# A change to a kernel

A Trainium2 kernel in Tile. Each change is traced through the code before it is run; then its result is given, and at the end why.

## The inputs

From the reference program:

~~~python
D_MODEL = 1024
BATCH = 1
SEQ = 512
DEPTH = 2
N_MIXERS = 2
DN_HEADS = 8
DN_HEAD_DIM = 128
DN_INNER = DN_HEADS * DN_HEAD_DIM
DN_CONV = 4
DN_CHUNK = 64
DN_IN_COLS = 4 * DN_INNER + 2 * DN_HEADS
CV_WIDTH = 31
MEM_LEN = 256
XA_HEADS = 4
XA_HEAD_DIM = D_MODEL // XA_HEADS
D_FF = 4 * D_MODEL
N_DN_LAYERS = (DEPTH + 1) // 2
N_CV_LAYERS = DEPTH // 2
RMS_EPS = 1e-6
LN_EPS = 1e-5
kernel_name = "hybrid_deltanet_conformer_xattn_trunk"
_drawn_inputs = setup_inputs
def setup_inputs(seed: int = 0) -> dict:
    key = jax.random.key(seed)
    ks = jax.random.split(key, 32)
    f32 = jnp.float32
    def nrm(k, shape, scale):
        return jax.random.normal(k, shape, f32) * scale
    def gain(k, shape):
        return 1.0 + 0.02 * jax.random.normal(k, shape, f32)
    dt = jax.random.uniform(ks[6], (N_DN_LAYERS, DN_HEADS), f32, 1e-3, 1e-1)
    return {
        "x": jax.random.normal(ks[0], (BATCH, SEQ, D_MODEL), f32),
        "mem": jax.random.normal(ks[1], (BATCH, MEM_LEN, D_MODEL), f32),
        "dn_norm": gain(ks[2], (N_DN_LAYERS, D_MODEL)),
        "dn_w_in": nrm(ks[3], (N_DN_LAYERS, D_MODEL, DN_IN_COLS), D_MODEL ** -0.5),
        "dn_w_conv": nrm(ks[4], (N_DN_LAYERS, DN_CONV, 3 * DN_INNER), DN_CONV ** -0.5),
        "dn_a_log": jnp.log(jax.random.uniform(ks[5], (N_DN_LAYERS, DN_HEADS), f32, 1.0, 16.0)),
        "dn_dt_bias": dt + jnp.log(-jnp.expm1(-dt)),
        "dn_out_norm": gain(ks[7], (N_DN_LAYERS, DN_HEAD_DIM)),
        "dn_w_out": nrm(ks[8], (N_DN_LAYERS, DN_INNER, D_MODEL), DN_INNER ** -0.5),
        "cv_norm": gain(ks[9], (N_CV_LAYERS, D_MODEL)),
        "cv_w_pw1": nrm(ks[10], (N_CV_LAYERS, D_MODEL, 2 * D_MODEL), D_MODEL ** -0.5),
        "cv_b_pw1": nrm(ks[11], (N_CV_LAYERS, 2 * D_MODEL), 0.02),
        "cv_w_dw": nrm(ks[12], (N_CV_LAYERS, CV_WIDTH, D_MODEL), CV_WIDTH ** -0.5),
        "cv_b_dw": nrm(ks[13], (N_CV_LAYERS, D_MODEL), 0.02),
        "cv_ln_g": gain(ks[14], (N_CV_LAYERS, D_MODEL)),
        "cv_ln_b": nrm(ks[15], (N_CV_LAYERS, D_MODEL), 0.02),
        "cv_w_pw2": nrm(ks[16], (N_CV_LAYERS, D_MODEL, D_MODEL), D_MODEL ** -0.5),
        "cv_b_pw2": nrm(ks[17], (N_CV_LAYERS, D_MODEL), 0.02),
        "xa_norm": gain(ks[18], (DEPTH, D_MODEL)),
        "xa_mem_norm": gain(ks[19], (DEPTH, D_MODEL)),
        "xa_w_q": nrm(ks[20], (DEPTH, D_MODEL, D_MODEL), D_MODEL ** -0.5),
        "xa_w_kv": nrm(ks[21], (DEPTH, D_MODEL, 2 * D_MODEL), D_MODEL ** -0.5),
        "xa_w_o": nrm(ks[22], (DEPTH, D_MODEL, D_MODEL), D_MODEL ** -0.5),
        "mlp_norm": gain(ks[23], (DEPTH, D_MODEL)),
        "mlp_w_up": nrm(ks[24], (DEPTH, D_MODEL, D_FF), D_MODEL ** -0.5),
        "mlp_w_down": nrm(ks[25], (DEPTH, D_FF, D_MODEL), D_FF ** -0.5),
        "final_norm": gain(ks[26], (D_MODEL,)),
    }
def setup_inputs(seed=0):
    import zlib
    import numpy as np
    out = dict(_drawn_inputs(seed))
    spreads = {}
    factors = {'dn_norm': 2.832,
     'dn_out_norm': 4.828,
     'cv_norm': 7.231,
     'cv_b_pw1': 7.209,
     'cv_b_dw': 3.95,
     'cv_ln_g': 6.89,
     'cv_ln_b': 7.95,
     'cv_b_pw2': 4.931,
     'xa_norm': 8.0,
     'xa_mem_norm': 8.0,
     'final_norm': 2.812}
    for name, (base, spread) in spreads.items():
        noise = np.random.default_rng([zlib.crc32(name.encode()), seed]).standard_normal(out[name].shape)
        drawn = base * np.exp(spread * noise) if base else spread * noise
        out[name] = __import__('jax').numpy.asarray(drawn.astype(out[name].dtype))
    for name, factor in factors.items():
        out[name] = (out[name] * factor).astype(out[name].dtype)
    return out
~~~

## The kernel

This version passes the check below. Parts that the changes do not touch are left out, as marked.

~~~python
from contextlib import ExitStack, nullcontext
import concourse.bass as bass
import concourse.tile as tile
from concourse import mybir
from concourse.masks import make_identity
from concourse._compat import with_exitstack
F32 = mybir.dt.float32
F32R = mybir.dt.float32r
AF = mybir.ActivationFunctionType
ALU = mybir.AluOpType
AX = mybir.AxisListType
P = 128
# ... lines 13 to 19 left out
OFF = {n: 8 * i for i, n in enumerate(_VECS)}
# ... lines 21 to 31 left out
def tile_trunk(ctx, tc, xT, memT, x_d, mem_d, prm_d, adt_d, bdw_d, tap_d, fin_d, w_ab, w_kq, w_v, w_z, w_dno, w_pw1, w_pw2,
# ... lines 33 to 45 left out
    def slot(dt=F32, s="u", shape=(P, NT)):
        return up.tile(list(shape), dt, tag="u", name=nm(s))
    def psum(s="ps"):
        return psp.tile([P, NT], F32, tag="ps", name=nm(s))
# ... lines 50 to 66 left out
    def c4(t):
        return t.rearrange("p (c i) -> p c i", c=4)
# ... lines 69 to 157 left out
    for kind, gq in DN_ORDER:
# ... lines 159 to 179 left out
    ws = {"next": 0, "split": 0, "load": 1, "raw": {0: raw0}, "hl": {}}
    def raw_tile(s="raw"):
        return wp.tile([P, 1024], F32, tag="raw", name=nm(s), bufs=RAWB)
    def wload():
        u = ws["load"]
        ws["load"] += 1
# ... lines 186 to 190 left out
        ws["raw"][u] = raw
# ... lines 192 to 194 left out
    def wsplit():
        u = ws["split"]
        ws["split"] += 1
        while ws["load"] <= need[u]:
            wload()
        (kind, i, *j), hf = order[u]
        raw = combos7(i, j[0], hf) if kind == "dn7" else ws["raw"].pop(need[u])
        h = wp.tile([P, 1024], F32R, tag="wh", name=nm("wh"), bufs=NW)
        lo = wp.tile([P, 1024], F32R, tag="wl", name=nm("wl"), bufs=NW)
        first = ws.pop("mg", None) if u != 4 else ws["rb"]
        with tc.issue_after(first.ins) if first else nullcontext():
            ins = [act.copy(h, raw)]
# ... lines 207 to 210 left out
        if not gp:
            ws["ins"] = ins[1]
        if u < 4:
            tc.keep_in_program_order(ins[1])
        ws["hl"][u] = (h, lo)
        if kind == "dn7":
            after7(i, j[0], hf)
    def wnext(key, hf):
        i = ws["next"]
        assert order[i] == (key, hf), (order[i], key, hf)
        while ws["load"] <= need[min(i + NRAW + 1 + 2 * (order[i][0][0] in ("up", "dn7")), len(order) - 1)]:
            wload()
        while ws["split"] < min(i + (NW if i > 2 else (1, 2, 2)[i]), len(order)):
            wsplit()
        ws["next"] += 1
        return ws["hl"].pop(i)
    T7 = {}
    def combos7(layer, g, u):
# ... lines 229 to 231 left out
        t = ws["raw"].pop(need[u + base7[layer, g]])
# ... lines 233 to 241 left out
        pe.matmul(ps, wh, xh, start=first, stop=False)
        pe.matmul(ps, wh, xl, start=False, stop=False)
        pe.matmul(ps, wl, xh, start=False, stop=last)
    def wk(w, k):
        c = slice(k * P, (k + 1) * P)
        return w[0][:, c], w[1][:, c]
    def proj(w, xs, ps, k0=0, k1=KT, inside=None):
# ... lines 249 to 259 left out
    def proj_moving(w, hf, q, xs, pss, cs_=None):
        for c, ps in enumerate(pss):
            if cs_ is not None and c not in cs_:
                continue
            cs = slice(c * P, (c + 1) * P)
            for kk in range(2):
                k = q * 4 + hf * 2 + kk
                xh, xl = xs[k]
                s = slice(kk * 512, (kk + 1) * 512)
# ... lines 269 to 271 left out
    def split(src, s):
        h = slot(F32R, s + "h")
        act.copy(h, src)
# ... lines 275 to 278 left out
    def run(mains, sides):
        last = max(int(k[0]) for k in sides) + 1
        for i in range(max(len(mains), last)):
            low = ws.get("ins")
# ... lines 283 to 294 left out
        def at(self, i, rank, f, *a):
            self.setdefault((i, rank), []).append(lambda: f(*a))
# ... lines 297 to 301 left out
    class Norm:
# ... lines 303 to 307 left out
        def parts(self, t, h, pin=lambda i: i):
            xh = slot(F32R, "xh")
            pin(act.activation(xh, h, AF.Copy, scale=pc(self.g, t)))
# ... lines 311 to 330 left out
        def stat(self):
# ... lines 332 to 335 left out
            act.activation(sd, ps, AF.Sqrt, bias=eps_rms, scale=1.0 / 1024)
            self.rb = slot(s="rb")
            dve.reciprocal(self.rb, sd)
        def stat_tok(self, ss):
            sd = small(4, "sd")
            tc.keep_in_program_order(act.activation(sd, ss, AF.Sqrt, bias=eps_rms, scale=1.0 / 1024))
            self.tok = small(4, "rstd")
            dve.reciprocal(self.tok, sd)
        def spread(self):
# ... lines 345 to 347 left out
            ws["rb"] = act.copy(self.rb, ps2)
            tc.keep_in_program_order(ws["rb"])
# ... lines 350 to 353 left out
    class DeltaNet:
        def __init__(self, norm):
# ... lines 356 to 361 left out
            for s in ("DtM", "KT", "Kt", "Ai", "QT", "BT", "U", "VT", "VB", "Z", "OG", "ps", "M"):
# ... lines 363 to 369 left out
        def gates(self):
# ... lines 371 to 388 left out
            act.activation(e1, abt[:, 0:32], AF.Exp, scale=-1.0)
# ... lines 390 to 415 left out
        def decay_const(self, gq):
            if gq == 0:
# ... lines 418 to 423 left out
                pool.tensor_copy(c4(self.R)[64:128], over_i(ind)[64:128])
            self.L[gq] = slot(F32R, "L")
            pool.tensor_copy(c4(self.L[gq])[0:64], over_i(headm[:, 4 * gq:4 * gq + 4])[0:64])
        def decay_sums(self):
# ... lines 428 to 430 left out
            act.copy(v, ps[:, 0:P])
            for a in (1, 3):
                rs = slice(32 * a, 32 * a + 32)
                tt(dve, v[rs], ps[rs, 0:P], v[rs].bitcast(F32), ALU.subtract)
            urgent.append(tt(dve, c4(self.R)[0:64], over_c(v.bitcast(F32))[0:64], over_i(ind)[0:64], ALU.mult))
        def decay_in(self, gq):
            urgent.append(stt(c4(self.L[gq])[64:128], over_c(self.V.bitcast(F32))[64:128], -1.0,
                over_i(headm[:, 4 * gq:4 * gq + 4])[64:128], ALU.mult, ALU.mult))
        def decay(self, hs):
            if 0 in hs:
# ... lines 441 to 445 left out
            for h in hs:
# ... lines 447 to 449 left out
                act.activation(dt, ps, AF.Relu, scale=-1.0)
                act.activation(dt, dt, AF.Exp, scale=-1.0)
                pool.affine_select(out=c4(dt), in_=c4(dt), pattern=[[0, 4], [1, P]], compare_op=ALU.is_ge, fill=0.0,
# ... lines 453 to 459 left out
        def conv_taps(self, raw, ti, npool):
            w = [pc("w_conv", ti * 4 + j) for j in range(4)]
            a = slot(s="cva")
            act.activation(a, raw[:, 0:512], AF.Copy, scale=w[0])
            for j in range(1, 4):
                if j <= npool:
                    b = slot(s="cvq")
                    act.activation(b, raw[:, j:j + 512], AF.Copy, scale=w[j])
# ... lines 468 to 475 left out
        def ev_k(self, h):
            self.M["k", h] = self.conv_raw(self.ps.pop(("k", h)))
        def tap_k(self, h):
            self.KT[h] = self.conv_taps(self.M.pop(("k", h)), 8 + h, CONV_K)
        def ev_q(self, h):
            self.M["q", h] = self.conv_raw(self.ps.pop(("q", h)))
        def tap_q(self, h):
            self.M["q", h] = self.conv_taps(self.M["q", h], h, CONV_Q)
        def k2(self, h):
            hc = slice(h * 4, h * 4 + 4)
# ... lines 486 to 490 left out
            psg = psum("G")
            for c in range(4):
                cs = slice(c * P, (c + 1) * P)
                pe.matmul(psg[:, cs], kT[:, cs], kT[:, cs], start=True, stop=True)
            sqk = slot(s="sqk")
            act.activation(sqk, ps, AF.Square)
            kt = slot(s="kt")
            act.copy(kt, ps)
            self.Kt[h] = kt
            bt0 = self.BT[h] = slot(s="bt")
            tt(dve, bt0, psg, self.DtM[h], ALU.mult)
            ssk = small(4)
            dve.tensor_reduce(out=ssk, in_=c4(sqk), op=ALU.add, axis=AX.X)
            ts(dve, self.sek[:, hc], ssk, EPS, ALU.add)
            rk = small(4)
            dve.reciprocal(rk, self.sek[:, hc])
            tt(dve, self.s_all[:, hc], rk, self.beta[:, hc], ALU.mult)
            tt(pool, c4(bt0), c4(bt0), over_i(self.s_all[:, hc]), ALU.mult)
        def q2(self, h):
            hc = slice(h * 4, h * 4 + 4)
            kT, qT = self.KT[h], self.M.pop(("q", h))
            ps = psum("ai")
            for c in range(4):
                cs = slice(c * P, (c + 1) * P)
                pe.matmul(ps[:, cs], kT[:, cs], qT[:, cs], start=True, stop=True)
            ai = self.DtM.pop(h)
            tt(dve, ai, ps, ai, ALU.mult)
            self.Ai[h] = ai
            self.QT[h] = qT
        def q3(self, h):
            ps, sq = psum("qt"), slot(s="sqq")
            for c in range(4):
                cs = slice(c * P, (c + 1) * P)
                pe.transpose(ps[:, cs], self.QT[h][:, cs], ident)
            for c in range(4):
                cs = slice(c * P, (c + 1) * P)
                act.activation(sq[:, cs], ps[:, cs], AF.Square, accum_out=self.ssq[:, 4 * h + c:4 * h + c + 1])
        def norm_q(self, gq):
            v = self.ssq[:, 16 * gq:16 * gq + 16]
            ts(dve, v, v, EPS, ALU.add, EPS * P, ALU.mult)
        def fs_in(self, h):
            gq, bt, n = h // 4, c4(self.BT[h]), h % 4 * 4
            if gq not in self.DB:
                self.DB[gq] = fsp.tile([P, 1024], F32, tag="fs", name=nm("DB"))
                pool.memset(self.DB[gq], 0.0)
            db = self.DB[gq].rearrange("p (i n) -> p i n", n=32)
            for b in range(4):
                bs = slice(32 * b, 32 * b + 32)
                (dve.tensor_copy if gq else act.copy)(db[bs, :, n:n + 4], bt[bs, :, bs].rearrange("p c i -> p i c"))
        def fs_begin(self, gq):
            X = fsp.tile([P, 1024], F32, tag="fs", name=nm("X"))
            pool.memset(X, 0.0)
            pool.memset(X[:, 0:1024:33], 1.0)
            FT = fsp.tile([P, 1024], F32, tag="fs", name=nm("FT"))
            dve.transpose(out=FT, in_=self.DB.pop(gq))
            self.fs[gq] = FT, X
        def fs_steps(self, gq, j0, j1):
            B3, X3 = [t.rearrange("p (i j) -> p i j", j=32) for t in self.fs[gq]]
            for j in range(j0, min(j1, 31)):
                n, w = 31 - j, j + 1
                tmp = slot(s="fst")
                t3 = tmp[:, 0:n * w].rearrange("p (i j) -> p i j", j=w)
                tt(dve, t3, B3[:, w:32, j:w].to_broadcast([P, n, w]),
                   X3[:, j:w, 0:w].to_broadcast([P, n, w]), ALU.mult)
                tt(dve, X3[:, w:32, 0:w], X3[:, w:32, 0:w], t3, ALU.subtract)
        def fs_end(self, gq):
            t = fsp.tile([P, 1024], F32, tag="fs", name=nm("UB"))
            dve.transpose(out=t, in_=self.fs[gq][-1])
            self.fs[gq] = t.rearrange("p (i n) -> p n i", n=32)
        def mg_pre(self, h):
            u0 = slot(s="u0")
            pool.memset(u0, 0.0)
            self.M[h] = u0, self.BT.pop(h)
        def mg_a(self, h):
            (u0, bt), n = self.M[h], slice(h % 4 * 4, h % 4 * 4 + 4)
            for b in range(4):
                bs = slice(32 * b, 32 * b + 32)
                (act.copy if b % 2 else dve.tensor_copy)(c4(u0)[bs, :, bs], self.fs[h // 4][bs, n, :])
            x0 = slot(s="x0")
            dve.transpose(out=x0, in_=u0)
# ... lines 571 to 577 stand in the diff
                        u0, x0, bt = self.M[hs[2 * j + i]]
                        for r in (32, 96):
                            o = r - 32 * j
                            pe.matmul(ps[o:o + 32, 2 * j + i, c, :], bt[:, c * P + r:c * P + r + 32],
                                      c4(x0)[:, c, r - 32:r], start=True, stop=True)
            for j in range(2):
                ij = slice(2 * j, 2 * j + 2)
                for r in (32, 96):
                    o = r - 32 * j
                    if r == 32:
                        self.w = act.activation(w[r:r + 32, ij], ps[o:o + 32, ij], AF.Copy, scale=-1.0)
                    else:
                        ts(dve, w[r:r + 32, ij], ps[o:o + 32, ij], -1.0, ALU.mult)
# ... lines 591 to 632 stand in the diff
        def tap_v(self, h):
            self.VT[h] = self.conv_taps(self.M.pop(("v", h)), 16 + h, CONV_V[h])
        def norm_k(self, gq):
            hs = slice(16 * gq, 16 * gq + 16)
            tt(dve, self.sdec[:, hs], self.s_all[:, hs], self.egd[:, 32 + 16 * gq:48 + 16 * gq], ALU.mult)
            for a, b in ((self.s_neg, self.s_all), (self.sdec_neg, self.sdec)):
                act.activation(a[:, hs], b[:, hs], AF.Copy, scale=-1.0)
        def root_k(self, gq):
            hs = slice(16 * gq, 16 * gq + 16)
            tc.keep_in_program_order(act.activation(self.nk[:, hs], self.sek[:, hs], AF.Sqrt))
        def v2(self, gq, c, heads=(0, 1, 2, 3)):
            if 0 in heads:
                self.ps["vt", c] = psum("vt")
            ps = self.ps["vt", c]
            for i in heads:
                pe.transpose(ps[:, i * P:(i + 1) * P], self.VT[4 * gq + i][:, c * P:(c + 1) * P], ident)
            if 3 not in heads:
                return
            vb = slot(s="vb")
            tt(dve, c4(vb), c4(ps), over_i(hcv(self.nk, gq, c)), ALU.mult)
            self.VB[gq, c] = vb
        def mm_z(self, gq, u, half):
            q, hf = u // 2, u % 2
            if u == 0 and half == 0:
                self.ps["z"] = [psum("z") for _ in range(4)]
            if half == 0:
                self.M["wz"] = wnext(("z", gq * 2 + q), hf)
            proj_moving(self.M["wz"], hf, q, self.xs, self.ps["z"], (0, 1) if half == 0 else (2, 3))
        def ev_z(self, gq):
            for c in range(4):
                z = slot(s="z")
                act.activation(z, self.ps["z"][c], AF.Silu, scale=self.tok[:, c:c + 1])
                self.Z[gq, c] = z
        def rec(self, gq, c, step):
            cs = slice(c * P, (c + 1) * P)
            hs = [(i, 4 * gq + i, slice(i * P, (i + 1) * P)) for i in range(4)]
            egl = self.egd[:, 0:32]
            M = self.M
            def egt(h):
                return self.egd[:, 64 + 4 * h + c:65 + 4 * h + c]
            if step == 0:
                r = self.VB[gq, c]
                if c > 0:
                    ps = psum("kS")
                    for i, h, isl in hs:
                        pe.matmul(ps[:, isl], self.KT[h][:, cs], self.S[gq][:, isl], start=True, stop=True)
                    r = slot(s="r")
                    for i, h, isl in hs:
                        urgent.append(stt(r[:, isl], ps[:, isl], egt(h), self.VB[gq, c][:, isl], ALU.mult, ALU.subtract))
                    if c < 3:
                        Se = slot(s="Se")
                        for i, h, isl in hs:
                            act.activation(Se[:, isl], self.S[gq][:, isl], AF.Copy, scale=egl[:, 4 * h + c:4 * h + c + 1])
                        M["Se"] = Se
                M["r"] = r
            elif step == 1:
                ps = psum("vn")
                for i, h, isl in hs:
                    pe.matmul(ps[:, isl], self.U[h][:, cs], M["r"][:, isl], start=True, stop=True)
                if c < 3:
                    M["vnd"] = vnd = slot(s="vnd")
                    urgent.append(tt(dve, c4(vnd), c4(ps), over_i(hcv(self.sdec_neg if c else self.sdec, gq, c)), ALU.mult))
                M["vn"] = vn = slot(s="vn")
                for i, h, isl in hs:
                    act.activation(vn[:, isl], ps[:, isl], AF.Copy,
                                   scale=(self.s_neg if c else self.s_all)[:, 4 * h + c:4 * h + c + 1])
            else:
                S0 = self.S[gq]
                if c < 3:
                    ps = psum("S")
                    for i, h, isl in hs:
                        pe.matmul(ps[:, isl], self.Kt[h][:, cs], M["vnd"][:, isl], start=True, stop=True)
                    S1 = slot(s="S")
                    if c == 0:
                        act.copy(S1, ps)
                    else:
                        urgent.append(tt(dve, S1, M["Se"], ps, ALU.add))
                    self.S[gq] = S1
                o = None
                if c > 0:
                    ps = psum("qS")
                    for i, h, isl in hs:
                        pe.matmul(ps[:, isl], self.QT[h][:, cs], S0[:, isl], start=True, stop=True)
                    o = slot(s="oq")
                    for i, h, isl in hs:
                        act.activation(o[:, isl], ps[:, isl], AF.Copy, scale=egt(h))
                pso = psum("o")
                for i, h, isl in hs:
                    pe.matmul(pso[:, isl], self.Ai[h][:, cs], M["vn"][:, isl], start=True, stop=True)
                M["o", gq, c] = pso, o
        def o_gate(self, gq, c):
            pso, o = self.M.pop(("o", gq, c))
# ... lines 725 to 727 left out
            if c == 0:
                self.M["ms", gq] = small(16)
            sq = slot(s="osq")
            for i in range(4):
                isl = slice(i * P, (i + 1) * P)
                act.activation(sq[:, isl], pso[:, isl], AF.Square, accum_out=self.M["ms", gq][:, 4 * c + i:4 * c + i + 1])
# ... lines 734 to 736 left out
        def o_norm(self, gq):
            me = small(16)
            stt(me.rearrange("p (c h) -> p c h", h=4), self.M.pop(("ms", gq)).rearrange("p (c h) -> p c h", h=4), 1.0 / P,
# ... lines 740 to 744 left out
            for c in range(4):
                og = c4(self.OG[gq, c])
                tt(dve if c > 2 - gq else pool, og, og, over_i(rc[:, 4 * c:4 * c + 4]), ALU.mult)
        def head_out(self, h):
            ps = psum("ogT")
            for c in range(4):
                cs = slice(c * P, (c + 1) * P)
                pe.transpose(ps[:, cs], self.OG[h // 4, c][:, (h % 4) * P:(h % 4 + 1) * P], ident)
            oh = slot(F32R, "oh")
            act.activation(oh, ps, AF.Copy, scale=pc("out_norm"))
# ... lines 755 to 773 left out
    def mem_stat():
        ss, sd = mem.pop("ss"), small(2, "msd")
        tt(dve, ss[:, 0:2], ss[:, 0:2], ss[:, 2:4], ALU.add)
        act.activation(sd, ss[:, 0:2], AF.Sqrt, bias=eps_rms, scale=1.0 / 1024)
        mem["tok"] = keepc(2, "mtok")
        dve.reciprocal(mem["tok"], sd)
    def mem_spread():
        ps = psum("mrs")
        spread_t(ps, mem["tok"], 2)
        mem["rs"] = slot(s="mrs")
        act.copy(mem["rs"][:, 0:256], ps[:, 0:256])
    def mem_gain(layer, half):
# ... lines 786 to 788 left out
        for j in (2 * half, 2 * half + 1):
# ... lines 790 to 794 left out
            for i in range(2):
                ks = slice(i * 256, (i + 1) * 256)
                src = mem["m"][j][:, ks]
                g = pc(gn, 2 * j + i)
                act.activation(mh[:, ks], src, AF.Copy, scale=g)
# ... lines 800 to 802 left out
    def kv_unit(layer, u):
# ... lines 804 to 806 left out
        if u < 8:
# ... lines 808 to 814 left out
            if hf == 1 and layer == 1:
                kh, kl = slot(F32R, "Kh"), slot(F32R, "Kl")
                act.copy(kh, mem["ps"])
# ... lines 818 to 839 left out
    def v_ev(layer, g):
        V = KV[layer][1]
        for mt in range(2):
            r, ps = mem["tok"][:, mt:mt + 1], mem["ps"][mt]
            vh, vl = slot(F32R, "Vh"), slot(F32R, "Vl")
            if layer == 1:
                act.copy(vh, ps)
                tt(dve, vl, ps, vh.bitcast(F32), ALU.subtract)
            else:
                act.activation(vh, ps, AF.Copy, scale=r)
# ... lines 850 to 855 left out
    def xattn(layer, norm, hres, nxt):
# ... lines 857 to 866 left out
        def sc(h):
            pr = []
            kh, kl = K[h]
            for tp in range(2):
                ps = psum("sc")
                mxn = small(2)
                for i in range(2):
                    t = tp * 2 + i
                    t_ = slice(t * P, (t + 1) * P)
                    o = ps[:, i * 256:(i + 1) * 256]
                    for d in range(2):
                        ks = slice(d * 256, (d + 1) * 256)
# ... lines 879 to 891 left out
                p3 = pe_.rearrange("p (t m) -> p t m", t=2)
                tt(pool, p3, p3, over_i(rs, 256), ALU.mult)
# ... lines 894 to 906 left out
        def pv(h):
            for d in range(2):
                ps = psum("pv")
                for mt in range(2):
                    vh, vl = V[mt, h // 2]
                    vs = slice((h % 2) * 256 + d * P, (h % 2) * 256 + (d + 1) * P)
# ... lines 913 to 940 left out
        w1, p1 = ow(1)
        proj(w1, outs, p1, 0, 6)
# ... lines 943 to 945 left out
        for k in (6, 7):
            proj(w0, outs, p0, k, k + 1)
            proj(w1, outs, p1, k, k + 1)
# ... lines 949 to 955 left out
    def mlp7(layer, norm, hres, nxt=None, mid=None):
# ... lines 957 to 963 left out
        def turn(i):
# ... lines 965 to 968 left out
            act.copy(a, ps)
# ... lines 970 to 978 left out
        def early(o, u0):
            tt(dve, u0[:, 256:512], u0[:, 256:512], u0[:, 0:256], ALU.subtract)
            o["11"], o["R3"] = pair(split(u0, "a"))
        def late(o, u0, u1):
            x, y, r = slot(s="s12"), slot(s="s4"), slot(F32R, "s4")
            tt(dve, x[:, 256:512], u1[:, 256:512], u0[:, 256:512], ALU.subtract)
            tt(dve, x[:, 0:256], u0[:, 0:256], x[:, 256:512], ALU.subtract)
# ... lines 986 to 988 left out
            act.copy(r[:, 0:256], y[:, 0:256])
            tt(dve, r[:, 256:512], y[:, 0:256], r[:, 0:256].bitcast(F32), ALU.subtract)
            o["S4"] = [r[:, 0:256], r[:, 256:512]]
        def dn7(g, ops):
            bank = {}
            def part(left, w, ps, c, h, opens, c0=0, c1=512):
                for kk in range(2):
                    k, s = 2 * h + kk, slice(kk * 512 + c0, kk * 512 + c1)
# ... lines 997 to 1000 left out
            def product(i):
# ... lines 1002 to 1007 left out
                if layer == 1 and (g, i) == (3, 6):
                    ws_.append(wnext(("dn7", layer, g), 13))
                    for h in range(2):
                        part(left, ws_[h], bank[key][0], 0, h, opens)
# ... lines 1012 to 1014 left out
                for c, h in todo:
                    if h == len(ws_):
                        ws_.append(wnext(("dn7", layer, g), 2 * i + 1))
                    part(left, ws_[h], bank[key][c], c, h, opens)
                    if h == 1:
                        evict(right, c, bank[key][c])
            def last_tile(left, ws_):
                cut, xs_ = (0, 320, 512), []
                for e in range(2):
                    c0, c1 = cut[e], cut[e + 1]
                    ps, x = psum("dn")[:, 0:c1 - c0], slot(s="fx")[:, 0:c1 - c0]
                    for h in range(2):
                        part(left, ws_[h], ps, 1, h, h == 0, c0, c1)
# ... lines 1028 to 1030 left out
            def into(key, c, ps, op=ALU.add):
                k = key + (c,)
                if k not in acc:
                    acc[k] = acc_tile(key)
                    act.activation(acc[k], ps, AF.Copy, scale=1.0 if op == ALU.add else -1.0)
# ... lines 1036 to 1064 left out
        def outs(tiles):
# ... lines 1066 to 1070 left out
            for k, i in enumerate(tiles):
# ... lines 1072 to 1081 left out
        def final(n, m, c):
            opens = n not in fin or fin[n][4][c] is None
            x = acc[n, m, c]
            gs = slice(512 - m * 512, 1024 - m * 512)
# ... lines 1086 to 1094 left out
            act.activation(sd[:, c:c + 1], s1[:, c:c + 1], AF.Sqrt, bias=s0[:, c:c + 1], scale=1.0 / 1024)
# ... lines 1096 to 1098 left out
            r = slice(cs[0], cs[-1] + 1)
            dve.reciprocal(rc[:, r], sd[:, r])
            for c in cs:
                y1, gs1 = ys[c]
                y = slot(s="y")
                rows = slice(n * 256 + c * P, n * 256 + c * P + P)
                act.activation(y1, y1, AF.Copy, scale=rc[:, c:c + 1])
                stt(y, acc[n, m, c], rc[:, c:c + 1], gt[0][:, gs], ALU.mult, ALU.mult)
                nc.sync.dma_start(out=yT[rows, gs1], in_=y1)
                nc.sync.dma_start(out=yT[rows, gs], in_=y)
        def close(xs_):
# ... lines 1110 to 1116 left out
            act.activation(sd[:, 1:2], s1[:, 1:2], AF.Sqrt, bias=s0[:, 1:2], scale=1.0 / 1024)
            dve.reciprocal(rc[:, 1:2], sd[:, 1:2])
            for x, c0, c1 in xs_:
                y, gs = slot(s="y")[:, 0:c1 - c0], slice(512 + c0, 512 + c1)
                stt(y, x, rc[:, 1:2], gt[0][:, gs], ALU.mult, ALU.mult)
                nc.sync.dma_start(out=yT[384:512, gs], in_=y)
            act.activation(y1, y1, AF.Copy, scale=rc[:, 1:2])
# ... lines 1124 to 1158 left out
    def conformer(norm, hres, nxt, rest):
# ... lines 1160 to 1175 left out
        def pw_ev(m):
# ... lines 1177 to 1181 left out
            if m == 0:
                x4 = c4(wp.tile([P, 544], F32, tag="cv", name=nm("xp"), bufs=NCV))
                pool.memset(x4[:, :, 0:8], 0.0)
                stt(x4[:, :, 8:136], c4(a), pc("b_pw1", m), c4(sg), ALU.add, ALU.mult)
                todo_p.extend(pool_conv(m, x4))
                return
            if m < NTAP:
                x7 = fsp.tile([P, 1024], F32, tag="fs", name=nm("x7"))[:, 0:1008].rearrange("p (q t) -> p q t", q=7)
                pool.memset(x7[:, :, 0:10], 0.0)
                stt(x7[:, 3:7, 8:136], c4(a), pc("b_pw1", m), c4(sg), ALU.add, ALU.mult)
                act.copy(x7[:, 0:3, 9:137], x7[:, 4:7, 8:136])
# ... lines 1193 to 1195 left out
            x4 = c4(x)
# ... lines 1197 to 1211 left out
        def pool_conv(m, x4):
            a = acc[m] = slot(s="ca")
            def tap(d):
                w, u, e = pc("w_tap", m * 31 + 30 - d), d // 4, d % 4
                if d == 0:
                    act.activation(c4(a), x4[:, :, 8:136], AF.Identity, scale=w, bias=pc("b_dw", m))
                    return
                b = slot(s="cvp")
                act.activation(c4(b)[:, e:4], x4[:, 0:4 - e, 8 - u:136 - u], AF.Copy, scale=w)
                if e:
                    act.activation(c4(b)[:, 0:e], x4[:, 4 - e:4, 7 - u:135 - u], AF.Copy, scale=w)
                tt(pool, a, a, b, ALU.add)
            return [lambda d=d: tap(d) for d in range(31)]
        def dve_conv(m, x7):
            def tap(d):
                w, u, e = pc("w_tap", m * 31 + 30 - d), d // 4, d % 4
                src = x7[:, 3 - e:7 - e, 8 - u:136 - u]
                if d == 0:
                    st["ca"] = psum("ca")
                    act.activation(c4(st["ca"]), src, AF.Identity, scale=w, bias=pc("b_dw", m))
                    return
                a = c4(st["ca"])
                first["tap"] = dve.scalar_tensor_tensor(out=a, in0=src, scalar=w, in1=a, op0=ALU.mult, op1=ALU.add)
                if d == 30:
                    acc[m] = slot(s="ca")
                    act.copy(acc[m], st.pop("ca"))
# ... lines 1238 to 1241 left out
            def tap_p(d):
                w, u, e = pc("w_tap", m * 31 + 30 - d), d // 4, d % 4
                y = b if d == n else slot(s="cvp")
                act.activation(c4(y), x7[:, 3 - e:7 - e, 8 - u:136 - u], AF.Copy, scale=w)
# ... lines 1246 to 1248 left out
            def join():
# ... lines 1250 to 1252 left out
                act.copy(acc[m], st.pop("ca"))
# ... lines 1254 to 1267 left out
        def turn(m):
# ... lines 1269 to 1272 left out
            for r in range(4):
                y = ps[:, r * P:(r + 1) * P]
                act.copy(Y[r][m // 4][:, m % 4 * P:m % 4 * P + P], y)
# ... lines 1276 to 1311 left out
        def ln_out(m):
# ... lines 1313 to 1316 left out
            act.activation(a, ps, AF.Silu, scale=pc("ln_g", m), bias=pc("ln_b", m))
# ... lines 1318 to 1324 left out
        after = {}
# ... lines 1326 to 1328 left out
        for i, (kind, u) in enumerate(CONV_SEQ):
# ... lines 1330 to 1350 left out
            gate = [x for x in (ws["ins"], mem.get("kf")) if x is not None] if i >= 15 else []
# ... lines 1352 to 1365 left out
    ws["split"], ws["hl"][0] = 1, hl0
    ws["raw"].pop(0)
    pin = tc.keep_in_program_order
    for i in range(4):
        s = slice(i * 256, (i + 1) * 256)
        pin(act.copy(hl0[0][:, s], raw0[:, s]))
        pin(tt(dve, hl0[1][:, s], raw0[:, s], hl0[0][:, s].bitcast(F32), ALU.subtract))
        for k in (2 * i, 2 * i + 1):
            n0.parts(k, xin[k], pin)
            if k == 0:
                wab3 = wab.rearrange("p (k x) -> p k x", k=KT)
                pin(act.copy(ab3[:, :, 0:16], wab3))
# ... lines 1378 to 1393 left out
            wsplit()
            root_table()
        pin(act.activation(xtok[c], xtok[c], AF.Square, accum_out=ss0[:, c:c + 1]))
    n0.stat_tok(ss0)
    D = DeltaNet(n0)
    mains, S = [], Sides()
    at = {}
    def main(kind, h):
        at[kind, h] = len(mains)
        k2 = (kind, h) == ("k", 2)
        mains.extend(halves((kind, h // 2), h % 2, n0.xs, D.ps, (kind, h), 3 if k2 else 4, {CUT_G: D.gates} if k2 else None))
    def mm_ab():
        w = wnext(("k", 0), 0)
        D.ps["ab"], D.ps["k", 0] = psum("ab"), psum("h")
        for k in range(KT):
            (xh, xl), (wh, wl), ps = n0.xs[k], wk(w, k), D.ps["k", 0]
            ab = D.ps["ab"]
            pe.matmul(ps, wh, xh, start=k == 0, stop=False)
            pe.matmul(ps, wl, xh, start=False, stop=False)
            if k:
                pe.matmul(ab[0:32, :], abp[:, 32 * k:32 * k + 32], xh, start=False, stop=False)
            pe.matmul(ps, wh, xl, start=False, stop=k == KT - 1)
            if k == 0:
                pe.matmul(ab[0:32, :], abp[:, 0:32], xh, start=True, stop=False)
            pe.matmul(ab[0:16, :], abp[:, 32 * k:32 * k + 16], xl, start=False, stop=k == KT - 1)
    mains.extend([mm_ab, lambda: None, lambda: None, lambda: None])
    at["k", 0] = 2
    for kind, gq in DN_ORDER:
        at[kind, "g", gq] = len(mains)
        if kind == "z":
            for u in range(4):
                for half in range(2):
                    mains.append(lambda gq=gq, u=u, half=half: D.mm_z(gq, u, half))
        else:
            for h in range(4 * gq, 4 * gq + 4):
                if (kind, h) != ("k", 0):
                    main(kind, h)
    at["kv"] = len(mains)
    for u in range(16):
        mains.append(lambda u=u: kv_unit(0, u))
    S.at(T_STAT + 1, 0, n0.spread)
    S.at(T_STAT + 1, 0, D.gates_in)
    for h in range(8):
        uk = max(at["k", h] + 1, T_STAT + 1)
        uq, uv = at["q", h] + 1, at["v", h] + 1
        for u, ev, t, tap, d, key, lag in ((uk, D.ev_k, TAPK.get(h, uk), D.tap_k, D.KT, h, LAG[0]),
                                           (uq, D.ev_q, TAPQ.get(h, uq), D.tap_q, D.M, ("q", h), LAG[1]),
                                           (uv, D.ev_v, TAPV[h], D.tap_v, D.VT, h, LAG[2])):
            S.at(u, 4, ev, h)
            rank = 4 if t == u else 5
            S.at(t, rank, tap, h)
            if (t, rank) == (T_DEC - 1, 5):
                S.at(T_DEC, 3, D.silu, d, key, True)
            else:
                S.at(t + lag, rank + 0.1, D.silu, d, key)
    for gq in range(2):
        S.at(at["z", "g", gq] + 7, 4, D.ev_z, gq)
    S.at(T_STAT + 2, 1, D.decay_const, 0)
    S.at(T_DEC - 1, 2, D.decay_sums)
    S.at(T_DEC - 1, 3, D.decay_in, 0)
    S.at(T_DEC, 2, D.decay, [0, 1, 2, 3])
    S.at(DEC1[0] - 2, 5, D.decay_const, 1)
    S.at(DEC1[0], 5, D.decay_in, 1)
    for i, hh in enumerate(([4, 5], [6, 7])):
        S.at(DEC1[i] + 2, 2, D.decay, hh)
    for h in range(8):
        S.at(K2[h], 2, D.k2, h)
        S.at(K2[h] + 2, 5, D.fs_in, h)
        S.at(Q2[h], 2, D.q2, h)
        S.at(Q3[h], 3, D.q3, h)
    for gq in range(2):
        f0, nf = FS[gq]
        S.at(f0, 5, D.fs_begin, gq)
        for i in range(nf):
            S.at(f0 + i, 6, D.fs_steps, gq, i * 31 // nf, (i + 1) * 31 // nf)
        S.at(f0 + nf, 1, D.fs_end, gq)
        for h in range(4 * gq, 4 * gq + 4):
            S.at(f0 + nf, 1, D.mg_a, h)
        S.at(f0 + 1, 7, D.norm_k, gq)
        S.at(f0 + nf + 2, 7, D.norm_q, gq)
# ... lines 1474 to 1484 stand in the diff
            S.at(u + 1, 0, D.v2, gq, c, (3,))
        n = 0
        for c in range(4):
            for step in range(3):
                S.at(REC[gq] + n, 0, D.rec, gq, c, step)
                n += 1
            S.at(REC[gq] + n + (c < 3 if gq == 1 else -(c == 1)), 5, D.o_gate, gq, c)
        S.at(ONORM[gq], 1, D.o_norm, gq)
    S.at(MSQ - 4, 7, mem_tok)
    for j in range(4):
        S.at(MSQ + j, 7, mem_square, j)
    S.at(MSQ + 6, 3, mem_stat)
    for gq in range(2):
        S.at(ROOT_K[gq], 7, D.root_k, gq)
    S.at(MEM, 7, mem_load)
    S.at(MEM + 4, 3, mem_spread)
    S.at(at["kv"] - MGAIN, 6, mem_gain, 0, 0)
    S.at(at["kv"] - MGAIN + 1, 6, mem_gain, 0, 1)
    os_, xres, wdo = [], [], {}
    def do_mm(q, m):
        if m % 2 == 0:
            wdo[0] = wnext(("do", 2 * q + m // 4), m // 2 % 2)
        ps = psum("do")
        for k in range(4):
            mm3(ps, wk(wdo[0], m % 2 * 4 + k), os_[4 * q + k], k == 0, k == 3)
        return ps
    def do_first(m):
        ps = do_mm(0, m)
        tt(dve, xres[m], ps, xres[m], ALU.add)
    S.at(at["kv"] + 4, 2, k_late)
    S.at(len(mains), 8, v_ev, 0, 1)
    at["do"] = len(mains)
    for m in range(8):
        mains.append(lambda m=m: do_first(m))
    for i in range(4):
        S.at(HO + i, 6, lambda i=i: os_.append(D.head_out(i)))
    S.at(at["do"] - 4, 8, lambda: xres.extend(load_x()))
    run(mains, S)
    h = []
    n1 = Norm("xa_norm0")
    def do_ev(m, ps):
        hn = slot(s="h")
        tt(dve, hn, ps, xres[m], ALU.add)
        h.append(hn)
        n1.add(m, hn)
    for i in range(4, 8):
        os_.append(D.head_out(i))
    for m in range(8):
        do_ev(m, do_mm(1, m))
    n2 = Norm("mlp_norm0")
    h = xattn(0, n1, h, n2)
    n3 = Norm("cv_norm")
    h, rest = mlp7(0, n2, h, n3, lambda: (mem_gain(1, 0), mem_gain(1, 1), taps(NTAP)))
    n4 = Norm("xa_norm1")
    h = conformer(n3, h, n4, rest)
    n5 = Norm("mlp_norm1")
    h = xattn(1, n4, h, n5)
    mlp7(1, n5, h)
NSLOT = 69
NCV = 6
NRAW = 3
RAWB = 6
BLOCKS7 = ["12", "22", "11", "21"]
PARTS7 = {"T3": ["12", "22"], "T1": ["12", "11"], "T2": ["22", "12", "11"]}
DONE7 = {"21": (0, 0), "22": (0, 1), "T1": (1, 1), "T4": (1, 0)}
ACC_CV = (("p",), (1, 0), (0, 0))
ORDER7 = [("11", "11", "a", True), ("R3", "T3", "b", True), ("S1", "T1", "c", True), ("12", "21", "a", False),
          ("R2", "T2", "b", False), ("S4", "22", "c", False), ("22", "T4", "e", True)]
LAST7 = [[ORDER7[_i] for _i in _o] for _o in ((0, 1, 2, 4, 5, 3, 6), (1, 0, 4, 2, 3, 5, 6))]
DN_ORDER = (("k", 0), ("q", 0), ("z", 0), ("v", 0), ("k", 1), ("q", 1), ("z", 1), ("v", 1))
LAG = (0, 0, 1)
WARM = 9
FENCE = 9
T_STAT = 5
CUT_G = 5
T_DEC = 13
NW = 3
CONV_K, CONV_Q, CONV_V = 0, 1, (1, 1, 0, 0, 1, 1, 0, 0)
DEC1 = (39, 45)
ROOT_K = (32, 72)
K2 = (16, 15, 18, 19, 45, 46, 49, 48)
# ... lines 1566 to 1572 stand in the diff
HO = 77
REC = (44, 75)
MEM = 50
MSQ = 26
TAPK = {2: 12, 3: 12}
TAPQ = {0: 12}
TAPV = (37, 38, 39, 40, 69, 69, 70, 71)
STAT = 2
TAPS_U = (6,) * 16 + (3, 2, 1, 2, 2, 2, 2, 2, 3) + (0,) * 7
TAPS_C = {5: 9, 6: 7, 7: 5}
SHARE = 8
CONV_SEQ = [("p", i) for i in range(16)] + [("k", i) for i in range(16)]
CONV_AFTER = [(3, ("t", 6)), (11, ("d", 1)), (14, ("c", 5, 0, 1, 2, 3)), (14, ("t", 7)), (16, ("c", 6, 0, 1, 2, 3)),
              (16, ("d", 2)), (18, ("c", 7, 0, 1, 2, 3)), (19, ("d", 0)), (23, ("d", 3)), (26, ("s", 0)), (27, ("d", 4)), (27, ("l", 0))]
CONV_AFTER += [(24, ("m", 3)), (25, ("m", 0)), (26, ("m", 1)), (27, ("m", 2))]
CONV_AFTER.sort(key=lambda a: (a[0], "ctdsml".find(a[1][0])))
CONV_AFTER += [(_i, ("o", _m)) for _m, _i in enumerate((29, 29, 30, 30, 30, 31, 31, 31))]
def _tiles_a(np, w):
    k, c = w.shape
    return w.reshape(k // 128, 128, c // 128, 128).transpose(2, 1, 0, 3)
def _pack_a(np, w, order=None):
    t = _tiles_a(np, w)
    if order is not None:
        t = t[order]
    m = t.shape[0]
    return np.ascontiguousarray(t.reshape(m // 2, 2, 128, 1024).transpose(0, 2, 1, 3).reshape(m // 2, 128, 2048))
def _pack_b(np, w):
    c = w.shape[1]
    t = w.reshape(2, 4, 128, c // 512, 512).transpose(3, 0, 2, 1, 4)
    return np.ascontiguousarray(t.reshape(c // 512 * 2, 128, 2048))
def _taps(np, w):
    wt = w.T.reshape(8, 4, 32, 31)
    e = np.zeros((4, 32, 8, 4, 9, 4), w.dtype)
    for s in range(4):
        for u in range(9):
            for r in range(4):
                d = r - s + 4 * u
                if 0 <= d <= 30:
                    e[s, :, :, :, u, r] = wt[:, :, :, 30 - d].transpose(2, 0, 1)
    e = e.reshape(128, 8, 4, 9, 4)
    e = np.concatenate([e[:, :, :, 0:8].reshape(128, 8, 128), e[:, :, :, 8].reshape(128, 8, 16)], axis=2)
    e = e.reshape(4, 32, 8, 9, 16)[:, :, NTAP:]
    t = np.zeros((8 - NTAP, 9, 4, 32, 16, 32), w.dtype)
    for c in range(32):
        t[:, :, :, c, :, c] = e[:, c].transpose(1, 2, 0, 3)
    return t.reshape(8 - NTAP, 9, 128, 512)
def _layout(np, i):
    i = {k: np.asarray(v) for k, v in i.items()}
    f = np.ascontiguousarray
    def vec(v):
        return v.reshape(-1, 128).T
    r = {}
    r["xT"] = f(i["x"][0].T)
    r["memT"] = f(i["mem"][0].T.reshape(4, 2, 128, 256).transpose(0, 2, 1, 3).reshape(4, 128, 512))
    r["x"] = f(i["x"][0])
    r["mem"] = f(i["mem"][0])
    vecs = [i["dn_norm"][0], i["cv_norm"][0], i["xa_norm"][0], i["xa_norm"][1], i["xa_mem_norm"][0],
            i["xa_mem_norm"][1], i["mlp_norm"][0], i["mlp_norm"][1], i["cv_ln_g"][0],
            i["cv_ln_b"][0], i["cv_b_pw2"][0], i["cv_b_dw"][0], i["cv_b_pw1"][0]]
    cols = [vec(v) for v in vecs]
    cols.append(i["dn_w_conv"][0].T.reshape(24, 128, 4).transpose(1, 0, 2).reshape(128, 96))
    cols.append(i["cv_w_dw"][0].T.reshape(8, 128, 31)[:NTAP].transpose(1, 0, 2).reshape(128, NTAP * 31))
    cols.append(i["dn_out_norm"][0].reshape(128, 1))
    r["prm"] = f(np.concatenate(cols, axis=1))
    r["adt"] = f(np.concatenate([i["dn_a_log"][0], i["dn_dt_bias"][0]]))
    r["bdw"] = f(i["cv_b_dw"][0])
    r["tap"] = f(_taps(np, i["cv_w_dw"][0]))
    r["fin"] = f(i["final_norm"])
    w = i["dn_w_in"][0]
    r["w_ab"] = f(w[:, 4096:].reshape(8, 128, 16).transpose(1, 0, 2).reshape(128, 128))
    r["w_kq"] = _pack_a(np, w[:, :2048], [8, 9, 10, 11, 0, 1, 2, 3, 12, 13, 14, 15, 4, 5, 6, 7])
    r["w_v"] = _pack_a(np, w[:, 2048:3072])
    r["w_z"] = _pack_b(np, w[:, 3072:4096])
    r["w_dno"] = f(_tiles_a(np, i["dn_w_out"][0]).reshape(2, 2, 2, 128, 2, 4, 128).transpose(4, 0, 3, 1, 2, 5, 6)
                   .reshape(4, 128, 2048))
    r["w_pw1"] = _pack_a(np, i["cv_w_pw1"][0], [m for h in range(8) for m in (h, 8 + h)])
    r["w_pw2"] = _pack_a(np, i["cv_w_pw2"][0])
    r["w_q"] = np.stack([_pack_a(np, i["xa_w_q"][j]) for j in range(2)])
    r["w_k"] = np.stack([_pack_a(np, i["xa_w_kv"][j][:, :1024]) for j in range(2)])
    r["w_vv"] = np.stack([_pack_b(np, i["xa_w_kv"][j][:, 1024:]) for j in range(2)])
# ... lines 1653 to 1671 left out
~~~

## The check

Each version is built for the chip and then run in the instruction-level simulator with its race detector on. The run must end, and the outputs must be finite and agree with the reference within bounds. A version can fail by a data race, a semaphore race, a deadlock, NaN or inf, wrong values, a read of memory that it has not written, or a refusal by the build. The simulator fills memory that was never written with NaN and refuses most reads of bytes that still belong to an earlier tile. Tile gives a tile its slot at its first write; tiles of one tag take their slots in the order in which the code first writes them, while other ready work may be reordered; a deadlock over slots is found when the kernel is built.

## Change 1, to the kernel above

~~~diff
--- before.py
+++ after.py
@@ -571,7 +571,9 @@
             self.M[h] = u0, x0, bt
         def mg_w(self, hs):
             ps = psum("mg").rearrange("p (i c x) -> p i c x", i=4, c=4)
-            w = slot(s="w").rearrange("p (i c x) -> p i c x", i=4, c=4)
+            w = slot(s="w")
+            pool.memset(w, 0.0)
+            w = w.rearrange("p (i c x) -> p i c x", i=4, c=4)
             for i in range(2):
                 for c in range(4):
                     for j in range(2):
@@ -591,42 +593,52 @@
             for i, h in enumerate(hs):
                 self.M[h] = *self.M[h], w[:, i]
         def mg_y(self, hs):
+            ps = psum("mg")[:, 0:3 * P].rearrange("p (i c x) -> p i c x", i=3, c=4)
+            for i in range(3):
+                for c in range(4):
+                    for part, j, h in ((1, 1, hs[i]), (0, 0, hs[i]), (2, 2, hs[i]), (3, i, hs[3])):
+                        u0, x0, bt, w = self.M[h]
+                        wc, d = w[:, c, :], c4(u0)[:, c, 96:128] if j == 2 else c4(u0)[:, c, 32:64]
+                        pe.matmul(ps[32 * part:32 * part + 32, i, c, :], *((d, wc) if j == 1 else (wc, d)),
+                                  start=True, stop=True)
+            for j in (1, 0, 2):
+                for i, h in enumerate(hs):
+                    part, i = (3, j) if i == 3 else (j, i)
+                    u0, x0, bt, w = self.M[h]
+                    o = (c4(u0)[0:32, :, 32:64], c4(x0)[32:64, :, 0:32], c4(u0)[64:96, :, 96:128])[j]
+                    p = ps[32 * part:32 * part + 32, i]
+                    if j == 2 or j == 0 and h % 2:
+                        dve.tensor_copy(o, p)
+                    else:
+                        ws["mg"] = act.copy(o, p)
             for h in hs:
-                u0, x0, bt, w = self.M[h]
-                ps = psum("mg")
-                p3 = ps[:, 0:P].rearrange("p (c x) -> p c x", c=4)
+                self.M[h] = self.M[h][:3]
+        def mg_half(self, hs, r0, operands, out):
+            ps = psum("mg").rearrange("p (j c x) -> p j c x", j=2, c=4)
+            rows = slice(r0, r0 + 64), slice(64 - r0, 128 - r0)
+            for j in range(2):
                 for c in range(4):
-                    w1, w3, d1, d3 = w[32:64, c, :], w[96:128, c, :], c4(u0)[32:64, c, 32:64], c4(u0)[96:128, c, 96:128]
-                    for r, l, m in ((32, d1, w1), (0, w1, d1), (64, w3, d3)):
-                        pe.matmul(p3[r:r + 32, c, :], l, m, start=True, stop=True)
-                act.copy(c4(x0)[32:64, :, 0:32], p3[32:64])
-                dve.tensor_copy(c4(u0)[64:96, :, 96:128], p3[64:96])
-                act.copy(c4(u0)[0:32, :, 32:64], p3[0:32])
-                self.M[h] = u0, x0, bt
-        def mg_half(self, hs, r0, operands, out):
-            ps = [psum("mg") for h in hs]
-            rows = [slice(abs(r0 - 64 * i), abs(r0 - 64 * i) + 64) for i in range(2)]
-            for c in range(4):
-                for h, p, r in zip(hs, ps, rows):
-                    pe.matmul(p[r, 64 * c:64 * c + 64], *operands(h, c), start=True, stop=True)
-            for h, p, r in zip(hs, ps, rows):
-                out(h, p[r, 0:256])
+                    for i in range(2):
+                        pe.matmul(ps[rows[i], j, c, :], *operands(hs[2 * j + i], c), start=True, stop=True)
+            for j in range(2):
+                for i in range(2):
+                    out(hs[2 * j + i], ps[rows[i], j])
         def mg_t(self, hs):
             def operands(h, c):
                 u0, x0, bt = self.M[h]
                 return bt[:, c * P + 64:c * P + P], c4(x0)[:, c, 0:64]
             def out(h, p):
-                t = slot(s="w")
-                ws["mg"] = act.activation(t[64:128, 0:256], p, AF.Copy, scale=-1.0)
+                t = slot(s="w")[:, 0:256].rearrange("p (c x) -> p c x", c=4)
+                ws["mg"] = act.activation(t[64:128], p, AF.Copy, scale=-1.0)
                 self.M[h] = self.M[h][0], t
             self.mg_half(hs, 64, operands, out)
         def mg_end(self, hs):
             def operands(h, c):
                 u0, t = self.M[h]
-                return t[64:128, 64 * c:64 * c + 64], c4(u0)[64:128, c, 64:128]
+                return t[64:128, c, :], c4(u0)[64:128, c, 64:128]
             def out(h, p):
                 u0 = self.U[h] = self.M.pop(h)[0]
-                dve.tensor_copy(c4(u0)[0:64, :, 64:128], p.rearrange("p (c x) -> p c x", c=4))
+                dve.tensor_copy(c4(u0)[0:64, :, 64:128], p)
             self.mg_half(hs, 0, operands, out)
         def ev_v(self, h):
             self.M["v", h] = self.conv_raw(self.ps.pop(("v", h)))
@@ -1474,11 +1486,8 @@
         for i in range(4):
             h = 4 * gq + i
             S.at(f0 + nf - 4 + i, 5, D.mg_pre, h)
-            if i == 3:
-                S.at(MG[gq], 1, D.mg_w, range(h - 3, h + 1))
-            for j, f in enumerate((D.mg_y, D.mg_t, D.mg_end)):
-                if i % 2:
-                    S.at(MG[gq] + 1 + j + i // 2, 1, f, (h - 1, h))
+        for j, f in enumerate((D.mg_w, D.mg_y, D.mg_t, D.mg_end)):
+            S.at(MG[gq] + j, 1, f, range(4 * gq, 4 * gq + 4))
         for c in range(4):
             u = at["v", 4 * gq + 3] + V2[gq]
             S.at(u, 3, D.v2, gq, c, (0, 1, 2))
@@ -1566,7 +1575,7 @@
 Q2 = (18, 20, 22, 23, 48, 50, 50, 53)
 Q3 = (24, 25, 27, 29, 55, 56, 57, 59)
 FS = ((22, 9), (52, 8))
-MG = (36, 68)
+MG = (37, 69)
 V2 = (10, 9)
 MGAIN = 12
 ONORM = (74, 88)
~~~

### Trace

**1. Hunks in order.**
- `mg_w`: `w` (tag `u`) gains `pool.memset(w, 0.0)` over [128, 512] before the rearrange; the evictions are unchanged.
- `mg_y`: four heads, one `psum("mg")` bank, columns 0:384 as (i=3, c=4, x=32). Operands `wc`, `d` now span 128 partitions. Output quadrant is `part`. Evictions go into `u0` and `x0`.
- `mg_half`: one bank for four heads as (j=2, c=4, x=64), where there was one bank per head. `rows` is a pair of 64-partition slices.
- `mg_t`: `t` is viewed as [128, 4, 64].
- `mg_end`: the operand becomes `t[64:128, c, :]`; `p` arrives already shaped.
- Schedule: `mg_w`, `mg_y`, `mg_t`, `mg_end` run once per group at `MG[gq] + 0..3`.
- `MG` goes from (36, 68) to (37, 69).

**2. `w`.** The memset is an SBUF write on GpSimd, which is legal. ScalarE then writes `w[32:64, ij]` and VectorE writes `w[96:128, ij]`. Tile orders these after the memset through the tile's access history. Partitions 0:32 and 64:96 hold zero, so the wide read `w[:, c, :]` meets written bytes only. The memset becomes the slot's first write, placed where `slot(s="w")` already stood, so the order of first writes in tag `u` within `mg_w` is unchanged. On the GpSimd queue it reads nothing, so no Q7 core depends on another core's output.

**3. `mg_y` values.** `pool.memset(u0, 0.0)` clears `u0`, and `mg_a` fills only the blocks `[bs, :, bs]`. So `c4(u0)[:, c, 32:64]` is nonzero only on rows 32:64, and `c4(u0)[:, c, 96:128]` only on rows 96:128.
- The conditional expression sits inside the tuple, so `wc = w[:, c, :]` and `d` takes 96:128 for j=2, otherwise 32:64.
- j=0: `wc.T @ d` keeps rows 32:64 only and equals the old `w1.T @ d1`, sent to `c4(u0)[0:32, :, 32:64]`.
- j=1: `d.T @ wc` equals the old `d1.T @ w1`, sent to `c4(x0)[32:64, :, 0:32]`.
- j=2: equals the old `w3.T @ d3`, sent to `c4(u0)[64:96, :, 96:128]`.

Do the finite rows 96:128 of `w` leak into j=0? They multiply zeros of `d`, so they do not. All 48 matmuls are traced before any eviction writes `u0`, so the zeros are still in place when read.

**4. `mg_y` indices.** Trip i=0, c=0 writes quadrant 1 (hs[0], j=1), quadrant 0, quadrant 2, and quadrant 3 (hs[3], j=0), all in columns 0:32. Trip i=1, c=2 uses columns 192:224, and hs[3] takes j=1. Trip i=2, c=3 uses columns 352:384, and hs[3] takes j=2. The eviction maps head 3 to `(3, j)` and the other heads to `(j, i)`, matching these writes. Shapes are [32, 4, 32] on both sides. Every read region was written. Each matmul has `start=True, stop=True`, so clearing the bits harms no open group. Contraction is 128 rows from partition 0, so every matmul here uses the same PE rows. The output at partitions 96:128 already appears in `mg_w` (r=96, j=0, o=96), and the Trainium skill (TensorE: Matmul & The Clock Gate) lists column positions 0, 32, 64 and 96. Head 3 evictions move quadrant 3 to partitions 0, 32 or 64, with one tensor input each and 32-aligned starts. ScalarE and VectorE share the bank, and Tile serializes two engines on one bank of one tile. This function holds.

**5. `mg_t` through `mg_half`, r0=64.** `rows` = (64:128, 0:64).
- j=0, c=0: hs[0] goes to partitions 64:128, columns 0:64; hs[1] goes to 0:64, same columns.
- j=1, c=3: hs[2] and hs[3] go to columns 448:512, the last of the bank's 512.

Operands `bt[:, c*P+64:c*P+P]` and `c4(x0)[:, c, 0:64]` span 128 partitions, so these are column tiles on disjoint partitions. `t[64:128]` is [64, 4, 64], matching `p`. `self.M[h][:3]` supplies the three names unpacked. `x0` columns 0:64 come from `dve.transpose` plus the j=1 eviction, both earlier in trace order. Nothing unwritten is read.

**6. `mg_end`, r0=0.** `rows` = (0:64, 64:128). The operands are `t[64:128, c, :]` and `c4(u0)[64:128, c, 64:128]`, a 64-row contraction starting at partition 64. Tile positions: i=0 gives (row 64, column 0), and i=1 gives (row 64, column 64). All 16 matmuls now write one bank. Is this the row-tile hazard? The Trainium skill (PSUM — Partial Sum Buffer) quotes that different column tiles may access one bank on disjoint partitions at once, while different row tiles may not. It warns that a collision between row tiles raises error 1004 or gives wrong sums. The return line fixes both operands at `64:128` for every h and c, so the row tile is the same throughout. The two column tiles cover quadrants 0–1 and 2–3. The neighbouring matmuls of `mg_t` use a separate `psum("mg")` tile. `t` rows 64:128 are the rows `mg_t` wrote; rows 0:64 are never read. The hazard does not arise.

**7. Schedule order.** Group 0: `mg_pre` at steps 27..30, `mg_a` at 31, then 37, 38, 39, 40. Group 1: `mg_pre` at 56..59, `mg_a` at 60, then 69, 70, 71, 72. The old `mg_end` ran at 39 and 40, then 71 and 72, so the last one has not moved. `self.U[h]` is first read at `rec` step 1, which is 45 and 76, after 40 and 72. `ws["mg"]` is now also set in `mg_y`. `wsplit` pops it and adds an issue-order edge to an already traced ScalarE instruction, so the edge points backwards in trace order and forms no cycle on its own. The body of `run` is left out.

**8. Slots.** PSUM tiles per group fall from 1+4+4+4 = 13 to 4. In tag `u`, four `t` tiles now live together from 39 to 40. The old order had `mg_t` pairs at 38 and 39, freed at 39 and 40; at 39, rank 1, `mg_end` of the first pair was registered before `mg_t` of the second, so about two were live. `x0` and `bt` of heads 0 and 1 live one step longer. `w` is released at 38 as before. `mg_t` frees each head's `x0` and `bt` once the matmuls run, before any `t` is first written, so eight slots return as four are taken. Steps 37–38 hold the same `u0`, `x0`, `bt` and `w` set that the old step 36–37 held, shifted by one step. The full count against `NSLOT = 69` cannot be formed from the printed lines, so a slot deadlock remains possible but is not shown.

**9. Weighing.** No printed line gives an unwritten read, a wrong index or an illegal operand. The riskiest new access is the shared bank in `mg_end`, closed by `return t[64:128, c, :], c4(u0)[64:128, c, 64:128]`. Next is the wide read of `w`, closed by `pool.memset(w, 0.0)`. The remaining risk is slot pressure in tag `u` from the one-step shift. The forecast is a pass.

Verdict before the run: it passes the check (chance of passing: 80 in 100).

### Result

The version passed the check. It also gave the right result on a Trainium2 chip.

## Why change 1 passed

A near version failed with a data race:

~~~text
PsumBankConflict: PSUM bank conflict (core 0): PE WRITE(mg_276_1407) and the earlier PE WRITE(mg_276_1407) both use PSUM bank 0, partitions 96-127, and nothing orders them: the earlier instruction is PE instruction #614 and engine PE is only synchronized with PE instructions through #569. PSUM collision: two Tensor Engine matmuls from different row tiles (stationary operands at SBUF partitions 32 and 96, tiling mode 32x32) write the same PSUM bank quadrant (partitions 96-127 and 96-127) without ordering. The PE array runs different row tiles of one tiling mode concurrently; on trn2 this is NRT error 1004 (PSUM_COLLISION) at 4 or more fp32 columns per matmul and silently wrong sums at 1-2 col [cut]
~~~

From that version to this one:

~~~diff
--- before.py
+++ after.py
@@ -572,5 +572,7 @@
         def mg_w(self, hs):
             ps = psum("mg").rearrange("p (i c x) -> p i c x", i=4, c=4)
-            w = slot(s="w").rearrange("p (i c x) -> p i c x", i=4, c=4)
+            w = slot(s="w")
+            pool.memset(w, 0.0)
+            w = w.rearrange("p (i c x) -> p i c x", i=4, c=4)
             for i in range(2):
                 for c in range(4):
@@ -597,6 +599,5 @@
                     for part, j, h in ((1, 1, hs[i]), (0, 0, hs[i]), (2, 2, hs[i]), (3, i, hs[3])):
                         u0, x0, bt, w = self.M[h]
-                        k = slice(96, 128) if j == 2 else slice(32, 64)
-                        wc, d = w[k, c, :], c4(u0)[k, c, k]
+                        wc, d = w[:, c, :], c4(u0)[:, c, 96:128] if j == 2 else c4(u0)[:, c, 32:64]
                         pe.matmul(ps[32 * part:32 * part + 32, i, c, :], *((d, wc) if j == 1 else (wc, d)),
                                   start=True, stop=True)
~~~

The weak place is `mg_y`, which packs four heads into one `psum("mg")` bank. The entry `(3, i, hs[3])` sends all three products of the fourth head to partitions 96:128.

In the near version that entry's `k` was 32:64 for i=0 and i=1 and 96:128 for i=2, so two row tiles wrote that quadrant in different columns. The message names stationary operands at partitions 32 and 96 and output partitions 96-127, which only this pair matches: the `mg` matmuls outside `mg_y` start their operands at partition 0 or 64, and the other three quadrants in `mg_y` each received one row tile.

The message states the rule: different row tiles of one tiling mode run concurrently and, without ordering, collide on one bank quadrant. The Trainium skill (PSUM — Partial Sum Buffer) reports the same measurement per bank and quadrant, though its AWS quotation forbids sharing the bank at all. The starting kernel's `mg_y` also used 32-row operands, but each quadrant received one row tile only.

The line `wc, d = w[:, c, :], c4(u0)[:, c, 96:128] if j == 2 else c4(u0)[:, c, 32:64]` makes all 48 matmuls contract 128 rows from partition 0, which is one row tile. The extra rows add nothing, because `u0` is zero outside its diagonal blocks. `pool.memset(w, 0.0)` fills partitions 0:32 and 64:96 of `w`, which no eviction writes; the wide read without it was not run.

The trace in hindsight. Step 4 decided it: "Contraction is 128 rows from partition 0, so every matmul here uses the same PE rows", supported by steps 2 and 3 on the zeros.

Step 4 never posed the row-tile question for quadrant 3. Step 9 ranked `mg_end` as riskiest, while the near version broke in `mg_y`.

Step 7 rested on the left-out body of `run`, and step 8 left the count against `NSLOT = 69` open. The build and the run settle both: no deadlock arose from slots or from the `ws["mg"]` edge.

To carry over. When several matmul outputs are packed into one PSUM bank, list for each 32-partition quadrant the start partitions of the operands that write it, and check that they form one row tile, or that writes from different row tiles of one tiling mode are ordered. Where operands are widened to 128 rows for that purpose, check that the added rows are written and contribute zero.
